# A change to a kernel

A Trainium2 kernel in raw Bass. Each change is traced through the code before it is run; then its result is given, and at the end why.

## The inputs

From the reference program:

~~~python
D_MODEL = 1024
BATCH = 1
SEQ = 256
DEPTH = 2
N_MIXERS = 2
N_RG_LAYERS = (DEPTH + 1) // 2
N_NSA_LAYERS = DEPTH // 2
RMS_EPS = 1e-6
D_FF = 4 * D_MODEL
D_RNN = D_MODEL
RG_BLOCKS = 4
RG_BLOCK_W = D_RNN // RG_BLOCKS
CONV_W = 4
RG_C = 8.0
N_HEADS = 16
HEAD_DIM = D_MODEL // N_HEADS
N_KV_GROUPS = 4
HEADS_PER_GROUP = N_HEADS // N_KV_GROUPS
CMP_LEN = 32
CMP_STRIDE = 16
CMP_RATIO = CMP_LEN // CMP_STRIDE
SLC_LEN = 64
N_SELECT = 16
WINDOW = 512
Q_BLOCK = 128
Q_COLS = N_HEADS * HEAD_DIM
KV_COLS = N_KV_GROUPS * HEAD_DIM
GATE_COLS = 3 * N_HEADS
NSA_IN_COLS = Q_COLS + 6 * KV_COLS + GATE_COLS
ALIBI_MAX = 8.0
NEG_INF = -1e30
FORCE_BONUS = 1e4
CHUNK = 64
N_A = DEPTH // 2
N_B = DEPTH - N_A
ALPHA = (2.0 * DEPTH) ** 0.25
BETA = (8.0 * DEPTH) ** -0.25
A_HEAD_DIM = 64
A_HEADS = D_MODEL // A_HEAD_DIM
LORA_W = 64
LORA_A = 64
LORA_G = 128
GN_EPS = 64e-5
B_HEAD_DIM = 64
B_HEADS = D_MODEL // (2 * B_HEAD_DIM)
SUBLN_EPS = 1e-5
REL_BUCKETS = 32
REL_MAX_DIST = 128
def setup_inputs(seed=0):
    out = dict(first_inputs(seed))
    for name, value in second_inputs(seed + 1).items():
        if name != "x":
            out[name + "_2"] = value
    return out
def setup_inputs(seed=0):
    import zlib
    import numpy as np
    out = dict(_drawn_inputs(seed))
    spreads = {}
    factors = {'norm_mix': 4.052,
     'norm_final': 2.861,
     'rg_b_a': 8.0,
     'rg_b_x': 8.0,
     'nsa_b_gate': 51.377,
     'nsa_pe_k': 60.474,
     'nsa_pe_v': 39.862,
     'a_w1_2': 5.345,
     'a_w2_2': 5.247,
     'a_a0_2': 6.697,
     'a_lnx_g_2': 16.612,
     'a_lnx_b_2': 44.118,
     'b_lam_2': 3.976,
     'b_subln_g_2': 5.523,
     'norm_ffn': 3.864}
    for name, (base, spread) in spreads.items():
        noise = np.random.default_rng([zlib.crc32(name.encode()), seed]).standard_normal(out[name].shape)
        drawn = base * np.exp(spread * noise) if base else spread * noise
        out[name] = __import__('jax').numpy.asarray(drawn.astype(out[name].dtype))
    for name, factor in factors.items():
        out[name] = (out[name] * factor).astype(out[name].dtype)
    return out
~~~

## The kernel

This version passes the check below. Parts that the changes do not touch are left out, as marked.

~~~python
import math
from contextlib import ExitStack
import concourse.bass as bass
import numpy as np
from concourse import mybir
P = 128
D = 1024
T = 256
NC = D // P
FF = 4 * D
TILE = 4096
RING = 3
# ... lines 13 to 28 left out
FBLOCKS = FF // 512
NORMS = 9
def _mlp_tiles(layer):
    return [f"{kind}{layer}_{b}" for b in range(FBLOCKS) for kind in ("up", "down")]
# ... lines 33 to 57 left out
CONST_COLS = [("dist", T), ("cmp_bias", 2 * 2 * 8 * NCMP), ("cmp_valid", 2), ("ident", P), ("mean_d", P),
# ... lines 59 to 67 left out
TURN, BANK, USE = {}, [], []
def _turns(name, n, first=None):
    TURN[name] = len(BANK)
    for i in range(n):
        b = (BANK[-1] + 1) % 8 if (first is None or i) and BANK else (first or 0)
        USE.append(BANK.count(b))
        BANK.append(b)
ACC, TR = {}, {}
def _norm_turns(i, order, transposes=True):
    ACC[i], TR[i] = {}, {}
    for j, half in enumerate(order):
        if j == 3 and transposes:
            for n in range(2):
                _turns(("tr", i, 0, n), 1, 4 + n)
                TR[i][(0, n)] = len(BANK) - 1
        _turns(("acc", i, half), 1, j)
        ACC[i][half] = len(BANK) - 1
    if transposes:
        for n in range(2):
            _turns(("tr", i, 1, n), 1, 6 + n)
            TR[i][(1, n)] = len(BANK) - 1
def _mlp_turns(layer):
    for b in range(FBLOCKS):
        _turns(("up", layer, b), 4, 4)
    _norm_turns(2 * layer + 2, [(0, 0), (0, 1), (1, 0), (1, 1)], layer < 3)
def _mixer_turns(layer):
    _norm_turns(2 * layer + 1, [(0, 0), (1, 0), (0, 1), (1, 1)])
_turns("first", 4, 4)
TR[0] = {(th, n): 2 * th + n for th in range(2) for n in range(2)}
# ... lines 97 to 148 left out
def build(nc, weights, params, consts, rows, heads, t5, x_in, out):
# ... lines 150 to 156 left out
    with ctx:
# ... lines 158 to 162 left out
        work = sb("work", [P, 17, NC * T])
# ... lines 164 to 172 left out
        psum = ctx.enter_context(nc.psum_tensor("psum", [P, 8, 512], f32))
# ... lines 174 to 176 left out
        act_split = over("act_split", 4, [P, NC, 2, T])
        act_raw = work[:, 4:6, :].rearrange("p a f -> p (a f)").rearrange("p (c s t) -> p c s t", c=NC, s=2)
        JUNK, XN = 14, 15
        spread_at = (con_at + 4 * (T + 2 * 2 * 8 * NCMP + 2 - D)) // 32 * 32
        spread = nc.alloc_sbuf_tensor_at("spread", [16, D], f32, offset=spread_at)
        scales = work[:, 16, :].rearrange("p (r d) -> p r d", r=2)
# ... lines 183 to 188 stand in the diff
        xc_raw = work[:, 9:11, :].rearrange("p a f -> p (a f)").rearrange("p (c s t) -> p c s t", c=NC, s=2)
        NSA_Q = 6
        nsa_k = work[:, 7, 0:1024].rearrange("p (b c t) -> p b c t", b=2, c=2)
        nsa_v = work[:, 7, 1024:2048].rearrange("p (k b g d) -> p k b g d", k=2, b=2, g=4)
        nsa_bias = work[:, 8:10, :].rearrange("p a f -> p (a f)").rearrange("p (u k) -> p u k", u=16)
# ... lines 194 to 237 left out
        def sig(name):
            if name not in sems:
                sems[name] = ctx.enter_context(nc.semaphore(name))
            return sems[name]
        slot_full = [sig(f"slot_full{i}") for i in range(RING)]
        bank_filled = sig("bank_filled")
# ... lines 244 to 250 left out
        def cst(name, parts=slice(0, P)):
            at, w = CONST_AT[name]
            return con[parts, at:at + w]
# ... lines 254 to 259 left out
        def bank(q, n=512):
            return psum[:, BANK[q], 0:n]
        def bank2(q, a=2):
            return psum[:, BANK[q], :].rearrange("p (a t) -> p a t", a=a)
        def half(i):
            return slice(64 * i, 64 * i + 64)
        def xt(th, n):
            return x[:, th, 512 * n:512 * n + 512]
        def read_out(eng, q):
            eng.wait_ge(bank_taken[BANK[q]], USE[q] + 1)
# ... lines 270 to 276 stand in the diff
                    eng.wait_ge(sig("down_done"), (FBLOCKS - 1) * layer + b + 1)
                else:
                    eng.wait_ge(bank_filled, ACC[2 * layer + 2][(1, 1)] + 1)
            elif name == "rw_lora":
                eng.wait_ge(bank_filled, TURN["g_z"] + 4)
            else:
                turn, i = TURN_OF[name]
                eng.wait_ge(bank_filled, TURN[turn] + i + 1)
        class Count:
            def __init__(self, eng):
                self.eng, self.n, self.last = eng, {}, None
            def done(self, ins, name):
                self.n[name] = self.n.get(name, 0) + 1
                self.last = name
                ins.then_inc(sig(name), 1)
            def taken(self, ins, q):
                self.last = f"bank_taken{BANK[q]}"
                self.n[self.last] = USE[q] + 1
                ins.then_inc(bank_taken[BANK[q]], 1)
            def settle(self):
                self.eng.wait_ge(sig(self.last), self.n[self.last])
# ... lines 298 to 320 left out
        def _(pe):
            mm = nc.tensor.matmul
            def open_bank(q):
                if USE[q]:
                    pe.wait_ge(bank_taken[BANK[q]], USE[q])
            def idle(q, n):
                for _ in range(n):
                    mm(bank(q), zeros[:, :], view(zeros[:, 0:1], [[0, 512]]), start=True, stop=True)
# ... lines 329 to 332 left out
            def split_tile(name):
                return high[:, HIGH_SLOT[name], :], low[:, TILE_AT[name] % RING, :]
            def quarter_in(name, quarter):
                pe.wait_ge(weights_split, SPLIT_AT[name] + quarter + 1)
            def acts_in(norm, k):
                if k % 4 == 0:
                    for th in range(2):
                        read_out(pe, TR[norm][(th, k // 4)])
            def product(out, w_hi, w_lo, x_hi, x_lo, start, stop):
                mm(out, w_hi, x_hi, start=start, stop=False)
                mm(out, w_hi, x_lo, start=False, stop=False)
                return mm(out, w_lo, x_hi, start=False, stop=stop)
            def norm(i, th, warm=0, halves=(0, 1)):
                for n in halves:
                    q = TR[i][(th, n)]
                    open_bank(q)
                    if n == 0:
                        idle(q, warm)
                    pe.wait_ge(sig("normed"), 4 * i + 2 * th + n + 1)
                    for c in range(4):
                        at = 512 * n + P * c
                        src = x[:, th, at:at + P] if i >= 4 else buf(XN)[:, th * D + at:th * D + at + P]
                        last = nc.tensor.transpose(bank(q)[:, P * c:P * c + P], src, cst("ident"))
                    last.then_inc(bank_filled, 1)
            def project(name, q, src, ready=None, warm=0, beside=None):
                w_hi, w_lo = split_tile(name)
                for m in range(4):
                    if m % 2 == 0:
                        open_bank(q + m // 2)
                        if m == 0:
                            idle(q, warm)
                    for k in range(NC):
                        if m == 0 and k % 2 == 0:
                            quarter_in(name, k // 2)
# ... lines 367 to 369 left out
                        last = product(bank2(q + m // 2)[:, m % 2, :], w_hi[:, at:at + P], w_lo[:, at:at + P],
# ... lines 371 to 375 left out
            def project_whole(name, q, src, ready=None, warm=0):
                w = whole_tile(name)
                for m in range(4):
                    if m % 2 == 0:
                        open_bank(q + m // 2)
                        if m == 0:
                            idle(q, warm)
                    for k in range(NC):
                        if m == 0 and ready:
                            ready(k)
                        last = mm(bank2(q + m // 2)[:, m % 2, :], w[:, k * 512 + m * P:k * 512 + m * P + P],
# ... lines 387 to 389 left out
            def project_tokens(name, turns, src, ready=None, beside=None):
                w_hi, w_lo = split_tile(name)
                for th, q in enumerate(turns):
                    t = slice(P * th, P * th + P)
                    open_bank(q)
                    for k in range(NC):
                        if th == 0 and k % 2 == 0:
                            quarter_in(name, k // 2)
                        if ready:
                            ready(th, k)
                        f = slice(k * 512, k * 512 + 512)
                        mm(bank(q), src[:, k, 0, t], w_hi[:, f], start=(k == 0), stop=False)
                        mm(bank(q), src[:, k, 0, t], w_lo[:, f], start=False, stop=False)
                        last = mm(bank(q), src[:, k, 1, t], w_hi[:, f], start=False, stop=(k == NC - 1))
                        if beside:
                            beside(th, k)
                    last.then_inc(bank_filled, 1)
            def project_out(name, i, src, ready=None):
                def front(th, k):
                    if (th, k) == (1, 5):
                        norm(i, 0)
                for n in range(2):
                    project_tokens(f"{name}{n}", [ACC[i][(th, n)] for th in range(2)], src,
                                   ready if n == 0 else None, front if n else None)
            def first_half(ready):
                def once(th, k):
                    if th == 0:
                        ready(k)
                return once
            def mlp(layer, warm):
# ... lines 420 to 438 stand in the diff
                        last.then_inc(bank_filled, 1)
                    name = f"down{layer}_{b}"
                    w_hi, w_lo = split_tile(name)
                    def down(m, th, n, pairs, start, stop):
                        for i, (a, w) in enumerate(pairs):
                            f = slice(m * D + n * 512, m * D + n * 512 + 512)
                            last = mm(bank(acc[(th, n)]), up_split[:, m, a, P * th:P * th + P], w[:, f],
# ... lines 446 to 460 stand in the diff
                            for n in range(2):
# ... lines 462 to 468 stand in the diff
                                last.then_inc(bank_filled, 1)
            pe.wait_ge(sig("zeroed"), 1)
            pe.wait_ge(sig("consts_in"), 16)
            norm(0, 0)
            norm(0, 1)
            project("rg_x0", TURN["rg_x0"], act_split, lambda k: acts_in(0, k), warm=8)
# ... lines 475 to 477 left out
            open_bank(q)
            mm(psum[0:8, BANK[q], 0:384], col("rel_bias", 0, 8)[0:32, :], t5_onehot,
               start=True, stop=True).then_inc(bank_filled, 1)
            project("rg_x1", TURN["rg_x1"], act_split)
            w_hi, w_lo = split_tile("rg_gates")
            for quarter in range(4):
                quarter_in("rg_gates", quarter)
            for blk in range(4):
                pe.wait_ge(sig("xc_split"), blk + 1)
                for g in range(2):
                    q = TURN["rg_gates"] + 2 * blk + g
                    open_bank(q)
                    for m in range(2):
                        for k in range(2):
                            at = ((g * 4 + blk) * 2 + k) * 256 + m * P
                            last = product(bank2(q)[:, m, :], w_hi[:, at:at + P], w_lo[:, at:at + P],
                                           xc_split[:, 2 * blk + k, 0, :], xc_split[:, 2 * blk + k, 1, :],
                                           k == 0, k == 1)
                    last.then_inc(bank_filled, 1)
            project("rg_y0", TURN["rg_y"], act_split)
            project("rg_y1", TURN["rg_y"] + 2, act_split)
            def hy_in(k):
# ... lines 500 to 507 stand in the diff
                        read_out(pe, TR[i][(th, k // 4)])
                return ready
            def second_norm(i):
                def beside(th, k):
                    if (th, k) in ((0, 5), (0, 6)):
                        norm(i, 1, halves=(k - 5,))
                return beside
            project_tokens("nsa_v", [TURN["v"], TURN["v"] + 1], act_split, first_values(2), second_norm(2))
            project("nsa_c", TURN["c_in"], act_split)
            q = TURN["lam"]
            open_bank(q)
            pe.wait_ge(sig("lam_prod"), 1)
            mm(bank(q, 2), cst("mean_d", slice(0, 64)), small[0:64, SM_LAM:SM_LAM + 2],
               start=True, stop=True).then_inc(bank_filled, 1)
            project("nsa_q0", TURN["q"], act_split)
            w_cmp = whole_tile("nsa_w1")
            hid = TURN["c_hid"]
            open_bank(hid)
# ... lines 526 to 535 left out
            project("nsa_q1", TURN["q"] + 2, act_split, beside=lambda step: step < 31 and compress(step))
            compress(31).then_inc(bank_filled, 1)
            q = TURN["gate"]
            open_bank(q)
            pe.wait_ge(sig("gate_split"), 1)
            for k in range(NC):
                f = slice(k * 48, k * 48 + 48)
                last = product(psum[0:48, BANK[q], 0:T], gate_split[:, 0, f], gate_split[:, 1, f],
                               act_split[:, k, 0, :], act_split[:, k, 1, :], k == 0, k == NC - 1)
# ... lines 545 to 547 left out
            open_bank(q)
# ... lines 549 to 552 left out
            for hf in range(2):
                q = TURN["c_v"] + hf
                open_bank(q)
# ... lines 556 to 562 left out
            for hf in range(2):
                open_bank(c_scores + hf)
            def beside_keys(step):
                if step == 10:
                    q = TURN["gate_t"]
                    open_bank(q)
                    read_out(pe, TURN["gate"])
                    for th in range(2):
                        last = nc.tensor.transpose(bank(q)[:, th * 48:th * 48 + 48], gate_rows[:, th * P:th * P + P],
                                                   cst("ident", slice(0, 48))[:, 0:48])
# ... lines 573 to 583 left out
            project("nsa_k", TURN["k"], act_split, beside=lambda step: step < 31 and beside_keys(step))
            for last in beside_keys(31):
                last.then_inc(bank_filled, 1)
            def nsa_scores(j):
                for th in range(2):
                    turns = [TURN[("score", j)] + 2 * th + hf for hf in range(2)]
                    for q in turns:
                        open_bank(q)
# ... lines 592 to 598 left out
            def compressed_transposes():
                pe.wait_ge(sig("c_probs"), 1)
                for hf in range(2):
                    q = TURN["c_pT"] + hf
                    open_bank(q)
                    for c in range(2):
                        for th in range(2):
                            last = nc.tensor.transpose(
                                bank(q)[:, (c * 2 + th) * P:(c * 2 + th) * P + P],
                                c_p[:, hf, th, 4 * c:4 * c + 4, :].rearrange("p a b -> p (a b)"), cst("ident"))
                    last.then_inc(bank_filled, 1)
            def nsa_transposes(j):
                for hf in range(2):
                    u = 2 * j + hf
                    pe.wait_ge(sig("probs_scaled"), 2 * u + 2)
                    for br in range(2):
                        q = TURN[("pT", j)] + 2 * hf + br
                        open_bank(q)
                        for at, th, kb in ((0, 0, 0), (1, 1, 0), (2, 1, 1)):
                            last = nc.tensor.transpose(bank(q)[:, at * P:at * P + P],
                                                       nsa_s[:, u % 6, th, br, kb * P:kb * P + P], cst("ident"))
                        last.then_inc(bank_filled, 1)
            def nsa_values(j):
                c, i = j // 4, j % 4
                q = TURN[("pv", j)]
                open_bank(q)
# ... lines 625 to 648 left out
                        read_out(pe, TURN["c_pT"] + i)
                if 2 <= j <= 9:
                    nsa_transposes(j - 2)
                if j >= 3:
                    nsa_values(j - 3)
# ... lines 654 to 661 stand in the diff
                open_bank(q)
                for k in range(NC):
                    last = mm(psum[out_rows, BANK[q], 0:T], w[:, at + k * n:at + k * n + n], src[:, k, :],
                              start=(k == 0), stop=(k == NC - 1))
                last.then_inc(bank_filled, 1)
            def lora_down(q0, w, at, rows, hid, hid_turn):
                read_out(pe, hid_turn)
                for m in range(NC):
                    q = q0 + m // 2
                    if m % 2 == 0:
                        open_bank(q)
                    last = mm(bank2(q)[:, m % 2, :], w[rows, at + m * P:at + m * P + P], hid,
# ... lines 674 to 676 left out
            def head_sums(q0, src, ready=None, counts=None):
                for i in range(4):
# ... lines 679 to 681 left out
                    open_bank(q)
                    mm(bank(q), cst("mean_head"), src[:, i * 512:i * 512 + 512],
                       start=True, stop=True).then_inc(bank_filled, 1)
            def head_rows(q, src, ready, counts):
                open_bank(q)
                for c in range(NC):
                    if c % 2 == 0:
                        pe.wait_ge(sig(ready), counts[c // 2])
                    last = mm(psum[0:16, BANK[q], 0:T], cst("head")[:, 14 - 2 * c:30 - 2 * c], src[:, c, :],
                              start=(c == 0), stop=(c == NC - 1))
                last.then_inc(bank_filled, 1)
            def head_spread(q0):
                for c in range(NC):
                    q = q0 + c // 2
                    if c % 2 == 0:
                        open_bank(q)
                    last = mm(bank2(q)[:, c % 2, :], spread[:, c * P:c * P + P], head_rstd, start=True, stop=True)
                    if c % 2:
                        last.then_inc(bank_filled, 1)
            def per_unit(q, c0, fn, width):
                open_bank(q)
# ... lines 703 to 714 left out
            open_bank(TURN["w_k"])
            idle(TURN["w_k"], 20)
# ... lines 717 to 719 left out
            lora_up(TURN["w_h"], w, 0, 64, slice(0, 64), chunks(RW_MIX_W), 2)
            lora_up(TURN["a_h"], w, 512, 64, slice(64, 128), chunks(RW_MIX_A), 3)
            lora_up(TURN["g_h"], w, 1024, 128, slice(0, 128), chunks(RW_MIX_G), 4)
            lora_down(TURN["w_z"], w, 2048, slice(0, 64), lora_h[0:64, 0, :], TURN["w_h"])
            lora_down(TURN["a_z"], w, 2048, slice(64, 128), lora_h[64:128, 0, :], TURN["a_h"])
            head_rows(TURN["kk"], chunks(RW_TMP), "kk_sq", [1, 1, 2, 2])
            lora_down(TURN["g_z"], w, 3072, slice(0, 128), lora_h[:, 1, :], TURN["g_h"])
# ... lines 727 to 735 left out
            project("rw_r0", TURN["w_r"], act_split, r_in)
            project("rw_r1", TURN["w_r"] + 2, act_split)
# ... lines 738 to 740 left out
            def swap(src):
                return lambda hf, c, tc: (src[hf, c, tc * CH:tc * CH + CH], cst("diag")[hf, :])
# ... lines 743 to 788 left out
            for tc in range(NT):
# ... lines 790 to 792 left out
                def heads(q, terms):
                    open_bank(q)
# ... lines 795 to 814 left out
            head_rows(TURN["gn_v"], chunks(RW_TMP2), "gn_sq", [1, 2, 3, 4])
            open_bank(TURN["gn_b"])
            idle(TURN["gn_b"], 8)
            pe.wait_ge(sig("gn_rstd"), 1)
            head_spread(TURN["gn_b"])
            def y_in(k):
# ... lines 821 to 828 stand in the diff
            project("da_q0", TURN["da_q"], act_split)
            project("da_q1", TURN["da_q"] + 2, act_split)
            project("da_k0", TURN["da_k"], act_split)
            project("da_k1", TURN["da_k"] + 2, act_split)
            pe.wait_ge(sig("bias_in"), 32)
            for i in range(6):
                q = TURN["bias"] + i
                open_bank(q)
                mm(bank(q), cst("flip"), buf(11, 2)[:, 512 * i:512 * i + 512],
# ... lines 838 to 842 left out
            for u in range(12):
                if u < 8:
                    for sub in range(2):
                        q = TURN[("dscore", u)] + sub
                        open_bank(q)
# ... lines 848 to 851 left out
                if 2 <= u <= 9:
                    v = u - 2
                    q = TURN[("dpT", v)]
                    open_bank(q)
                    idle(q, 22 if v == 0 else 6)
                    pe.wait_ge(sig("da_mixed"), v + 1)
                    for at in range(3):
                        last = nc.tensor.transpose(bank(q)[:, at * P:at * P + P],
                                                   da_s[:, v % 4, 0, at * P:at * P + P], cst("ident"))
                    last.then_inc(bank_filled, 1)
                if 3 <= u <= 10:
# ... lines 863 to 865 left out
                    open_bank(q)
# ... lines 867 to 871 left out
                if u >= 5 and u % 2 == 1:
                    i = (u - 5) // 2
                    q = TURN[("subln", i)]
                    pe.wait_ge(sig("da_sq"), i + 1)
                    open_bank(q)
                    mm(bank(q), cst("mean_d"), buf(DA_SQ)[:, i * 512:i * 512 + 512],
                       start=True, stop=True).then_inc(bank_filled, 1)
            def o_in(k):
# ... lines 880 to 887 stand in the diff
            done, settle, taken = own.done, own.settle, own.taken
            A = nc.scalar.activation
            def filled(q):
                act.wait_ge(bank_filled, q + 1)
            def split(name, quarters=range(4)):
                n = TILE_AT[name]
                for quarter in quarters:
                    if quarter == 0:
                        act.wait_ge(slot_full[n % RING], 16 * (n // RING + 1))
                        if PAIR_BEFORE[name]:
                            tile_done(act, PAIR_BEFORE[name])
                    f = slice(1024 * quarter, 1024 * quarter + 1024)
                    A(high[:, HIGH_SLOT[name], f], ring[:, n % RING, f], ACT.Copy).then_inc(weights_high, 1)
# ... lines 901 to 913 left out
            def acts_high(i, th, n):
                q = TR[i][(th, n)]
                filled(q)
                done(A(act_split[:, 4 * n:4 * n + 4, 0, P * th:P * th + P], bank2(q, 4), ACT.Copy), "acts_high")
            def norm(i, next_tile=None):
                def out(th):
                    for n in range(2):
                        if i == 4:
                            q = TR[4][(th, n)]
                            filled(q)
                            taken(A(chunks(RW_X8)[:, 4 * n:4 * n + 4, P * th:P * th + P], bank2(q, 4), ACT.Copy), q)
                        elif i < 8:
                            acts_high(i, th, n)
                if i == 0:
                    for th in range(2):
                        for n in range(2):
                            square(i, th, n)
                    root(i, 0)
                    out(0)
                    root(i, 1)
                    out(1)
                    return
                order = sorted(ACC[i], key=lambda tn: ACC[i][tn])
                for half in order[0:2]:
                    if i < 5:
                        square(i, *half)
                if next_tile:
                    split(next_tile)
                if i < 5 and order[2] == (0, 1):
                    square(i, 0, 1)
                root(i, 0)
                if i < 5 and order[2] == (1, 0):
                    square(i, 1, 0)
                out(0)
                if i < 5:
                    square(i, 1, 1)
# ... lines 950 to 962 stand in the diff
                    elif next_tile:
                        split(next_tile)
            def values_high(dst, src, i, ready, name):
                act.wait_ge(sig(ready), i + 1)
                done(A(dst[:, 2 * i:2 * i + 2, 0, :], src[:, 2 * i:2 * i + 2, 1, :], ACT.Copy), name)
            norm(0)
# ... lines 969 to 973 left out
            def conv_in(i):
                q = TURN[f"rg_x{i // 2}"] + i % 2
                filled(q)
                taken(A(rg_xp[:, 2 * i:2 * i + 2, 3:3 + T], bank2(q), ACT.Copy), q)
            def xc_high(i):
                act.wait_ge(sig("conv_done"), i + 1)
                done(A(xc_split[:, 2 * i:2 * i + 2, 0, :], chunks(RG_XC)[:, 2 * i:2 * i + 2, :], ACT.Copy), "xc_high")
# ... lines 981 to 984 left out
            taken(A(tv_rows[0:8, :], psum[0:8, BANK[q], 0:384], ACT.Copy), q)
# ... lines 986 to 994 left out
            for blk in range(4):
                for g, (dst, bias) in enumerate(((RG_R, "b_a"), (RG_I, "b_x"))):
                    q = TURN["rg_gates"] + 2 * blk + g
                    filled(q)
                    for m in range(2):
                        c = 2 * blk + m
                        ins = A(chunks(dst)[:, c, :], bank2(q)[:, m, :], ACT.Sigmoid, bias=col(bias, c))
# ... lines 1002 to 1016 left out
            for i in range(3):
                q = TURN["rg_y"] + i
                filled(q)
                taken(A(chunks(RG_Y)[:, 2 * i:2 * i + 2, :], bank2(q), ACT.Gelu_apprx_tanh), q)
# ... lines 1021 to 1024 left out
            taken(A(chunks(RG_Y)[:, 6:8, :], bank2(q), ACT.Gelu_apprx_tanh), q)
# ... lines 1026 to 1028 left out
            norm(1, "up0_0")
            mlp(0, "nsa_v")
            norm(2)
            split("nsa_c")
            w_gate = col("w_gate", 0, 8 * 48)
            done(A(gate_split[:, 0, :], w_gate, ACT.Copy), "gate_high")
            for i in range(2):
                q = TURN["v"] + i
                filled(q)
                taken(A(nsa_v[:, i, :, :, :].rearrange("p b g d -> p (b g d)"), bank(q), ACT.Copy), q)
            split("nsa_q0")
            for kv in range(2):
                q = TURN["c_in"] + kv
                filled(q)
                taken(A(c_in[:, kv, :, :], bank2(q), ACT.Copy), q)
# ... lines 1044 to 1047 left out
            def queries(i):
                q = TURN["q"] + i
                filled(q)
                taken(A(chunks(NSA_Q)[:, 2 * i:2 * i + 2, :], bank2(q), ACT.Copy, scale=DH ** -0.5), q)
# ... lines 1052 to 1065 left out
            for i in range(2):
                q = TURN["k"] + i
                filled(q)
                taken(A(nsa_k[:, i, :, :], bank2(q), ACT.Copy), q)
            for j in range(12):
                if j >= 4:
                    q = TURN[("pv", j - 4)]
                    filled(q)
                    done(A(act_split[:, j - 4, 0, :], bank(q, T), ACT.Copy), "heads_high")
# ... lines 1075 to 1087 left out
                if j == 2:
                    for i in range(2):
                        q = TURN["c_pT"] + i
                        filled(q)
                        taken(A(c_pT[:, i, :, :].rearrange("p c t -> p (c t)"), bank(q), ACT.Copy), q)
# ... lines 1093 to 1095 left out
            norm(3, "up1_0")
            mlp(1, None)
            norm(4)
            for i in range(4):
                q = TURN["w_k"] + i
                filled(q)
                taken(A(chunks(RW_K)[:, 2 * i:2 * i + 2, :], bank2(q), ACT.Copy), q)
# ... lines 1103 to 1107 left out
            taken(A(lora_h[64:128, 0, :], psum[64:128, BANK[q], 0:T], ACT.Copy), q)
# ... lines 1109 to 1115 left out
            def sigmoids(name, dst, bias):
                for c in range(NC):
                    q = TURN[name] + c // 2
                    filled(q)
                    ins = A(chunks(dst)[:, c, :], bank2(q)[:, c % 2, :], ACT.Sigmoid, bias=col(bias, c))
# ... lines 1121 to 1123 left out
            for i in range(4):
                values_high(act_split, act_raw, i, "r_raw", "r_high")
# ... lines 1126 to 1130 left out
            for i in range(4):
                q = TURN["g_z"] + i
                filled(q)
                taken(A(chunks(RW_G)[:, 2 * i:2 * i + 2, :], bank2(q), ACT.Copy), q)
# ... lines 1135 to 1142 left out
            def receptance(i):
                q = TURN["w_r"] + i
                filled(q)
                taken(A(chunks(RW_R)[:, 2 * i:2 * i + 2, :], bank2(q), ACT.Copy), q)
# ... lines 1147 to 1157 left out
            for name, dst in (("vt", RW_VT), ("bt", RW_BT), ("kt", RW_KT)):
                for i in range(4):
                    q = TURN[name] + i
                    filled(q)
                    taken(A(buf(dst)[:, i * 512:i * 512 + 512], bank(q), ACT.Copy), q)
            for l in range(1, LEVELS):
                for i in range(4):
                    q = TURN[("inv_t", l)] + i
                    filled(q)
                    taken(A(buf(RW_T1)[:, i * 512:i * 512 + 512], bank(q), ACT.Copy), q)
                if l < 5:
                    split("rw_o0", [l - 1])
            for tc in range(NT):
                q = TURN[("wkv", tc)]
                filled(q)
                taken(A(rw_g.rearrange("p c i -> p (c i)"), bank(q), ACT.Copy), q)
                filled(q + 1)
                taken(A(rw_u.rearrange("p c i -> p (c i)"), bank(q + 1), ACT.Copy), q + 1)
                filled(q + 2)
                taken(A(chunks(RW_YO)[:, :, tc * CH:tc * CH + CH],
                       bank(q + 2).rearrange("p (c i) -> p c i", c=NC), ACT.Copy), q + 2)
            for i in range(4):
                s = slice(i * 512, i * 512 + 512)
# ... lines 1181 to 1184 left out
            for i in range(4):
                values_high(act_split, act_raw, i, "y_raw", "y_high")
            split("rw_o1")
            norm(5, "up2_0")
            mlp(2, "da_v0")
            norm(6)
            split("da_v1")
            def feature_major(name, dst, i, scale=1.0):
                q = TURN[name] + i
                filled(q)
                taken(A(chunks(dst)[:, 2 * i:2 * i + 2, :], bank2(q), ACT.Copy, scale=scale), q)
            for i in range(4):
                q = TURN["da_v"] + i
                filled(q)
                taken(A(da_v[:, i % 2, (i // 2) * 512:(i // 2) * 512 + 512], bank(q), ACT.Copy), q)
# ... lines 1200 to 1212 left out
            for u in range(14):
# ... lines 1214 to 1222 left out
                if 2 <= u <= 9:
# ... lines 1224 to 1228 left out
                    taken(A(da_pT[:, v % 2, :], bank(q, 384), ACT.Copy), q)
                if 3 <= u <= 10:
# ... lines 1231 to 1233 left out
                    taken(A(chunks(DA_O)[:, v, :], bank(q, T), ACT.Copy), q)
                    if v % 2:
                        settle()
                        s = slice((v - 1) * T, (v + 1) * T)
# ... lines 1238 to 1242 left out
                if u >= 8 and u % 2 == 0:
                    values_high(act_split, act_raw, (u - 8) // 2, "o_raw", "o_high")
            values_high(act_split, act_raw, 3, "o_raw", "o_high")
            split("da_o1")
            norm(7, "up3_0")
            mlp(3, None)
            norm(8)
        @block.vector
        def _(dve):
# ... lines 1252 to 1254 left out
            def filled(q):
                dve.wait_ge(bank_filled, q + 1)
            def step(ins):
                done(ins, "vector_step")
            def split(name, quarters=range(4)):
                n = TILE_AT[name]
                for quarter in quarters:
                    dve.wait_ge(weights_high, SPLIT_AT[name] + quarter + 1)
                    f = slice(1024 * quarter, 1024 * quarter + 1024)
                    V.tensor_tensor(low[:, n % RING, f], ring[:, n % RING, f],
                                    high[:, HIGH_SLOT[name], f].bitcast(f32), ALU.subtract).then_inc(weights_split, 1)
# ... lines 1266 to 1277 left out
            def stats(i, th):
# ... lines 1279 to 1289 left out
                if i >= 5:
                    for n in range(2):
                        step(V.scalar_tensor_tensor(xt(th, n), xt(th, n), stat(i, th, 12),
                                                    scales[:, 0, 512 * n:512 * n + 512], ALU.subtract, ALU.mult))
            def apply(i, th):
                dve.wait_ge(sig("norm_rstd"), 2 * i + th + 1)
                for n in range(2):
                    f = slice(512 * n, 512 * n + 512)
# ... lines 1298 to 1306 left out
            def acts_low(i, th, n):
                q = TR[i][(th, n)]
                dve.wait_ge(sig("acts_high"), 4 * (i if i < 4 else i - 1) + 2 * th + n + 1)
                t, c = slice(P * th, P * th + P), slice(4 * n, 4 * n + 4)
                taken(V.tensor_tensor(act_split[:, c, 1, t], bank2(q, 4), act_split[:, c, 0, t].bitcast(f32),
                                      ALU.subtract), q)
            def norm(i, next_tile=None):
                if i == 0:
                    dve.wait_ge(sig("first_row_in"), 16)
                    stats(i, 0)
                    apply(i, 0)
                    stats(i, 1)
                    apply(i, 1)
                    for th in range(2):
                        for n in range(2):
                            acts_low(i, th, n)
                    return
                order = sorted(ACC[i], key=lambda tn: ACC[i][tn])
                for th, n in order[0:2]:
                    add_in(i, th, n)
                if next_tile:
                    split(next_tile)
                if order[2] == (0, 1):
                    add_in(i, 0, 1)
                dve.wait_ge(sig("rows_in"), 16 * i)
                stats(i, 0)
                apply(i, 0)
                if order[2] == (1, 0):
                    add_in(i, 1, 0)
                if i not in (4, 8):
                    acts_low(i, 0, 0)
                    acts_low(i, 0, 1)
                add_in(i, 1, 1)
                stats(i, 1)
                apply(i, 1)
                if i not in (4, 8):
# ... lines 1343 to 1353 stand in the diff
                        dve.wait_ge(sig("up_high"), at)
                        V.tensor_tensor(up_split[:, m, 1, :], up_sq[:, m, :], up_split[:, m, 0, :].bitcast(f32),
                                        ALU.subtract).then_inc(sig("up_split"), 1)
                    if b < FBLOCKS - 1:
                        split(f"up{layer}_{b + 1}")
                    elif next_tile:
                        split(next_tile)
            def values_low(dst, src, i, ready, name):
                dve.wait_ge(sig(ready), i + 1)
                c = slice(2 * i, 2 * i + 2)
                done(V.tensor_tensor(dst[:, c, 1, :], src[:, c, 1, :], dst[:, c, 0, :].bitcast(f32), ALU.subtract), name)
            done(V.memset(zeros[:, :], 0.0), "zeroed")
            done(V.memset(rg_xp[:, :, 0:3], 0.0), "conv_padded")
            norm(0)
# ... lines 1368 to 1413 left out
            def xc_low(i):
                dve.wait_ge(sig("xc_high"), i + 1)
                c = slice(2 * i, 2 * i + 2)
                done(V.tensor_tensor(xc_split[:, c, 1, :], chunks(RG_XC)[:, c, :], xc_split[:, c, 0, :].bitcast(f32),
                                     ALU.subtract), "xc_split")
# ... lines 1419 to 1429 left out
            for i in range(2):
                s = slice(i * 1024, i * 1024 + 1024)
# ... lines 1432 to 1440 left out
            for i in range(2):
                s = slice(i * 1024, i * 1024 + 1024)
# ... lines 1443 to 1450 left out
            def hy(i):
                read_out(dve, TURN["rg_y"] + i)
                c = slice(2 * i, 2 * i + 2)
# ... lines 1454 to 1467 left out
            norm(1, "up0_0")
            mlp(0, "nsa_v")
            norm(2)
            split("nsa_c")
            dve.wait_ge(sig("gate_high"), 1)
            done(V.tensor_tensor(gate_split[:, 1, :], col("w_gate", 0, 8 * 48), gate_split[:, 0, :].bitcast(f32),
                                 ALU.subtract), "gate_split")
# ... lines 1475 to 1486 left out
            step(V.tensor_tensor(nlam, small[:, SM_LAM + 1:SM_LAM + 2], small[:, SM_LAM:SM_LAM + 1], ALU.subtract))
# ... lines 1488 to 1494 left out
            for hf in range(2):
                q = TURN["c_v"] + hf
                filled(q)
                for i in range(4):
                    r = slice(32 * i, 32 * i + NCMP)
# ... lines 1500 to 1504 left out
            def logits(j):
                if j >= 3:
                    filled(TURN[("pT", j - 3)] + 3)
                elif j == 2:
                    dve.wait_ge(sig("c_probs"), 1)
                for th in range(2):
                    nk = P * (th + 1)
                    for hf in range(2):
# ... lines 1513 to 1515 left out
                        for br in range(2):
                            at = SM_MAX + (u % 6) * 4 + th * 2 + br
                            ins = V.tensor_tensor_reduce(nsa_s[:, u % 6, th, br, 0:nk], bank2(q)[:, br, 0:nk],
# ... lines 1519 to 1532 left out
            def compressed_logits():
                for hf in range(2):
# ... lines 1535 to 1537 left out
                    taken(V.tensor_tensor(s, bank(q, 256).rearrange("p (a n) -> p a n", n=16)[:, :, 0:NCMP],
                                          cst("cmp_bias").rearrange("p (h a n) -> p h a n", h=2, n=NCMP)[:, hf, :, :],
# ... lines 1540 to 1912 left out
        for th in range(2):
# ... lines 1914 to 1986 left out
    for layer in range(DEPTH):
# ... lines 1988 to 2005 left out
~~~

## The check

Each version is built for the chip and then run in the instruction-level simulator with its race detector on. The run must end, and the outputs must be finite and agree with the reference within bounds. A version can fail by a data race, a semaphore race, a deadlock, NaN or inf, wrong values, a read of memory that it has not written, or a refusal by the build. The simulator fills memory that was never written with NaN and refuses most reads of bytes that still belong to an earlier tile.

## Change 1, to the kernel above

~~~diff
--- before.py
+++ after.py
@@ -183,6 +183,8 @@
         up_split = over("up_split", 6, [P, 4, 2, T])
         up_relu = work[:, 7, 0:1024].rearrange("p (m t) -> p m t", m=4)
         up_sq = work[:, 7, 1024:2048].rearrange("p (m t) -> p m t", m=4)
+        up_relu_tokens = work[:, 7, 0:1024].rearrange("p (h f) -> p h f", h=2)
+        up_sq_tokens = work[:, 7, 1024:2048].rearrange("p (h f) -> p h f", h=2)
         RG_H, RG_XC, RG_R, RG_I, RG_A, RG_U, RG_Y = 6, 8, 11, 12, 13, 14, 15
         rg_xp = work[:, 6:8, :].rearrange("p a f -> p (a f)")[:, 0:NC * (T + 3)].rearrange("p (c t) -> p c t", c=NC)
         xc_split = over("xc_split", 9, [P, NC, 2, T])
@@ -270,7 +272,7 @@
         def tile_done(eng, name):
             if name[0:2] == "up":
                 layer, b = name[2:].split("_")
-                eng.wait_ge(bank_filled, TURN[("up", int(layer), int(b))] + 4)
+                eng.wait_ge(bank_filled, TURN[("up", int(layer), int(b))] + (4 if int(b) else 3))
             elif name[0:4] == "down":
                 layer, b = (int(i) for i in name[4:].split("_"))
                 if b < FBLOCKS - 1:
@@ -420,19 +422,38 @@
                 acc = ACC[2 * layer + 2]
                 for half in acc:
                     open_bank(acc[half])
+                i = 2 * layer + 1
+                first = TURN[("up", layer, 0)]
+                def first_transposes(th):
+                    q = first + 1 + 2 * th
+                    open_bank(q)
+                    pe.wait_ge(sig("first_squared"), 2 * layer + th + 1)
+                    for m in range(4):
+                        last = nc.tensor.transpose(bank(q)[:, P * m:P * m + P], up_sq_tokens[:, th, P * m:P * m + P],
+                                                   cst("ident"))
+                    last.then_inc(bank_filled, 1)
+                def first_ready(th, k):
+                    if k % 4 == 0:
+                        read_out(pe, TR[i][(th, k // 4)])
+                def first_beside(th, k):
+                    at = k - (5 if layer < 2 else 6)
+                    if th == 0 and at in (0, 1):
+                        norm(i, 1, halves=(at,))
+                    if (th, k) == (1, 4):
+                        first_transposes(0)
+                open_bank(first)
+                idle(first, warm)
+                project_tokens(f"up{layer}_0", [first, first + 2], act_split, first_ready, first_beside)
                 for b in range(FBLOCKS):
                     name = f"up{layer}_{b}"
-                    w_hi, w_lo = split_tile(name)
-                    for m in range(4):
+                    if b:
+                        w_hi, w_lo = split_tile(name)
+                    for m in range(4 if b else 0):
                         q = TURN[("up", layer, b)] + m
                         open_bank(q)
-                        if b == 0 and m == 0:
-                            idle(q, warm)
                         for k in range(NC):
                             if m == 0 and k % 2 == 0:
                                 quarter_in(name, k // 2)
-                                if b == 0:
-                                    acts_in(2 * layer + 1, k)
                             at = k * 512 + m * P
                             last = product(bank(q, T), w_hi[:, at:at + P], w_lo[:, at:at + P],
                                            act_split[:, k, 0, :], act_split[:, k, 1, :], k == 0, k == NC - 1)
@@ -446,15 +467,26 @@
                                       start=start and i == 0, stop=stop and i == len(pairs) - 1,
                                       skip_group_check=True)
                         return last
-                    if b < FBLOCKS - 1:
+                    if b == 0:
+                        for th in range(2):
+                            read_out(pe, first + 1 + 2 * th)
+                            for m in range(4):
+                                if th == 0:
+                                    quarter_in(name, m)
+                                for a, w in ((0, w_hi), (0, w_lo), (1, w_hi)):
+                                    for n in range(2):
+                                        last = down(m, th, n, [(a, w)], m == 0 and a == 0 and w is w_hi, False)
+                                if (th, m) == (0, 1):
+                                    first_transposes(1)
+                        last.then_inc(sig("down_done"), 1)
+                    elif b < FBLOCKS - 1:
                         for m in range(4):
                             quarter_in(name, m)
-                            pe.wait_ge(sig("up_split"), 4 * FBLOCKS * layer + 4 * b + m + 1)
+                            pe.wait_ge(sig("up_split"), 4 * (FBLOCKS - 1) * layer + 4 * (b - 1) + m + 1)
                             for th in range(2):
                                 for a, w in ((0, w_hi), (0, w_lo), (1, w_hi)):
                                     for n in range(2):
-                                        last = down(m, th, n, [(a, w)], b == 0 and m == 0 and a == 0 and w is w_hi,
-                                                    False)
+                                        last = down(m, th, n, [(a, w)], False, False)
                         last.then_inc(sig("down_done"), 1)
                     else:
                         for th in range(2):
@@ -462,7 +494,7 @@
                                 for m in range(4):
                                     if th == 0 and n == 0:
                                         quarter_in(name, m)
-                                        pe.wait_ge(sig("up_split"), 4 * FBLOCKS * layer + 4 * b + m + 1)
+                                        pe.wait_ge(sig("up_split"), 4 * (FBLOCKS - 1) * layer + 4 * (b - 1) + m + 1)
                                     last = down(m, th, n, [(0, w_hi), (0, w_lo), (1, w_hi)], False, m == 3)
                                     if (th, n, m) == (1, 1, 1) and layer < 3:
                                         norm(2 * layer + 2, 0)
@@ -500,8 +532,7 @@
                 if k % 2 == 0:
                     pe.wait_ge(sig("hy_split"), k // 2 + 1)
             project_out("rg_o", 1, xc_split, first_half(hy_in))
-            norm(1, 1, 14)
-            mlp(0, 6)
+            mlp(0, 2)
             def first_values(i):
                 def ready(th, k):
                     if k % 4 == 0:
@@ -654,8 +685,7 @@
             def heads_in(k):
                 read_out(pe, TURN[("pv", k)])
             project_out("nsa_o", 3, act_split, first_half(heads_in))
-            norm(3, 1, 14)
-            mlp(1, 6)
+            mlp(1, 2)
             norm(4, 1, 12)
             def lora_up(q, w, at, n, out_rows, src, ready):
                 pe.wait_ge(sig("mixed"), 4 * ready)
@@ -821,8 +851,7 @@
                 if k % 2 == 0:
                     pe.wait_ge(sig("y_split"), k // 2 + 1)
             project_out("rw_o", 5, act_split, first_half(y_in))
-            norm(5, 1, 14)
-            mlp(2, 6)
+            mlp(2, 2)
             v = TURN["da_v"]
             project_tokens("da_v0", [v, v + 1], act_split, first_values(6), second_norm(6))
             project_tokens("da_v1", [v + 2, v + 3], act_split)
@@ -880,8 +909,7 @@
                 if k % 2 == 0:
                     pe.wait_ge(sig("o_split"), k // 2 + 1)
             project_out("da_o", 7, act_split, first_half(o_in))
-            norm(7, 1, 14)
-            mlp(3, 6)
+            mlp(3, 2)
         @block.scalar
         def _(act):
             own = Count(act)
@@ -950,13 +978,28 @@
                 root(i, 1)
                 out(1)
             def mlp(layer, next_tile):
-                for b in range(FBLOCKS):
+                def first_relu(th):
+                    q = TURN[("up", layer, 0)] + 2 * th
+                    filled(q)
+                    taken(A(up_relu_tokens[:, th, :], bank(q), ACT.Relu), q)
+                def first_high(th):
+                    q = TURN[("up", layer, 0)] + 1 + 2 * th
+                    filled(q)
+                    done(A(up_split[:, :, 0, P * th:P * th + P], bank2(q, 4), ACT.Copy), "first_high")
+                split(f"down{layer}_0")
+                first_relu(0)
+                first_high(0)
+                first_relu(1)
+                split(f"up{layer}_1", [0, 1])
+                first_high(1)
+                split(f"up{layer}_1", [2, 3])
+                for b in range(1, FBLOCKS):
                     for m in range(4):
                         split(f"down{layer}_{b}", [m])
                         q = TURN[("up", layer, b)] + m
                         filled(q)
                         taken(A(up_relu[:, m, :], bank(q, T), ACT.Relu), q)
-                        act.wait_ge(sig("up_squared"), 4 * FBLOCKS * layer + 4 * b + m + 1)
+                        act.wait_ge(sig("up_squared"), 4 * (FBLOCKS - 1) * layer + 4 * (b - 1) + m + 1)
                         A(up_split[:, m, 0, :], up_sq[:, m, :], ACT.Copy).then_inc(sig("up_high"), 1)
                     if b < FBLOCKS - 1:
                         split(f"up{layer}_{b + 1}")
@@ -1343,11 +1386,28 @@
                     acts_low(i, 1, 0)
                     acts_low(i, 1, 1)
             def mlp(layer, next_tile):
-                for b in range(FBLOCKS):
+                def first_square(th):
+                    read_out(dve, TURN[("up", layer, 0)] + 2 * th)
+                    r = up_relu_tokens[:, th, :]
+                    done(V.tensor_tensor(up_sq_tokens[:, th, :], r, r, ALU.mult), "first_squared")
+                def first_low(th):
+                    q = TURN[("up", layer, 0)] + 1 + 2 * th
+                    dve.wait_ge(sig("first_high"), 2 * layer + th + 1)
+                    t = slice(P * th, P * th + P)
+                    taken(V.tensor_tensor(up_split[:, :, 1, t], bank2(q, 4), up_split[:, :, 0, t].bitcast(f32),
+                                          ALU.subtract), q)
+                split(f"down{layer}_0")
+                first_square(0)
+                first_low(0)
+                first_square(1)
+                split(f"up{layer}_1", [0, 1])
+                first_low(1)
+                split(f"up{layer}_1", [2, 3])
+                for b in range(1, FBLOCKS):
                     for m in range(4):
                         split(f"down{layer}_{b}", [m])
                         q = TURN[("up", layer, b)] + m
-                        at = 4 * FBLOCKS * layer + 4 * b + m + 1
+                        at = 4 * (FBLOCKS - 1) * layer + 4 * (b - 1) + m + 1
                         read_out(dve, q)
                         V.tensor_tensor(up_sq[:, m, :], up_relu[:, m, :], up_relu[:, m, :],
                                         ALU.mult).then_inc(sig("up_squared"), 1)
~~~

### Trace

1. The diff, in order.
 - Two views of `work[:, 7]`: `up_relu_tokens` (floats 0:1024) and `up_sq_tokens` (1024:2048), each 2 x 512.
 - `tile_done` for `up*_0` waits for TURN+3 instead of +4.
 - PE `mlp`: block 0 becomes `project_tokens` into turns first and first+2, with transposes into first+1 and first+3. `norm(i, 1)` moves inside it.
 - PE down for b=0 waits with `read_out` instead of `up_split`; later blocks count 4*(FBLOCKS-1) per layer. The last block is recounted too.
 - Four call sites lose `norm(odd, 1, 14)` and pass warm=2.
 - ACT `mlp` gains `first_relu` and `first_high` (semaphore `first_high`), then loops from b=1.
 - DVE `mlp` gains `first_square` and `first_low` (semaphore `first_squared`), then loops from b=1.

2. Views. Block-0 relu writes [128 tokens, 512] at 512*th, and squares go to 1024+512*th; the slot ends at 2048. Both sides of each operation are [P, 512], within bounds.

3. Does `+ 3` free `up*_0` too early? Turn first+2 is filled by the last matmul of `project_tokens` for th=1, which takes `bank_filled` to first+3. After it only transposes and down products run, and they do not read the up tile. The Trainium skill says in its TensorE page that matmuls complete in program order, so every reader is done at that value. Closed.

4. `bank_filled` is one counter, so fills must come in turn order. Mixer turns end ..., tr(0,0), tr(0,1), acc(1,1), tr(1,0), tr(1,1), then up first..first+3. For layer 0 the PE stream gives tr(0,*) at (1,5) of the last `project_out`, then acc(1,1). Next come tr(1,0) after k=5 and tr(1,1) after k=6 of th=0, then first at the end of th=0. After that `first_transposes(0)` fills first+1 at (1,4), the end of th=1 fills first+2, and `first_transposes(1)` fills first+3 in down at (0,1). For layers 2 and 3 the halves fall at k=6 and 7, still before the end of th=0. The order holds.

5. Banks. `_turns(("up", layer, b), 4, 4)` gives 4, 5, 6, 7; TR halves use 4, 5 (th 0) and 6, 7 (th 1). Bank 4 accumulates while transposes enter 6 and 7. Bank 6 accumulates for th=1 while bank 5 takes transposes. No `first_mm` falls into another open group's bank. Each write has an `open_bank`: bank 4 waits for tr(0,0), 5 for tr(0,1), 6 for tr(1,0), 7 for tr(1,1), all taken by DVE `acts_low`. The idles write bank 4 after `open_bank(first)`. Each new turn is taken once: 4 and 6 by ACT relu, 5 and 7 by DVE low. So `USE` for b=1 is right.

6. Could PE block on work that lies behind it? `open_bank(acc[half])` now precedes `norm(i, 1)`. Bank 3's previous user is acc(1,1) of norm i, taken by `add_in(i, 1, 1)`. DVE reaches that after `acts_low(i, 0, *)`, which needs only tr(0,*), already filled. `norm(i, 1)` then waits for `normed`, reached by DVE through `stats` and `apply(i, 1)` with ACT's root; neither needs a later PE step.

7. Wait chain after that. ACT: `split(down_0)`, `first_relu(0)` (first filled), `first_high(0)`, `first_relu(1)`, quarters 0-1 of up_1, `first_high(1)`, quarters 2-3. DVE: `split(down_0)`, square(0), low(0), square(1), quarters 0-1, low(1), quarters 2-3.
 - PE at (1,4) needs square(0), which needs relu(0), which needs only first. No cycle.
 - ACT `first_high(0)` needs first+1, filled at (1,4).
 - ACT's split of up_1 waits, if its pair is up_0, for first+3, which relu(1) has already met. Its ring slot follows the tile three back, the mixer's last output tile, finished by PE. `PAIR_BEFORE`'s table is left out; the spacing is inferred from the two-tile pattern.
 - PE at (0,1) in down needs square(1), available without first+3.
 - PE th=1 needs low(1), which needs `first_high(1)`, which needs first+3, just issued. The chain ends.

8. Split counters. Tile order stays up_0, down_0, up_1, down_1, ...: up_0 inside `norm`, then down_0, then up_1 in quarters. From b=1 the loop splits down_b and then up_(b+1), so up_1 is not split twice. ACT and DVE agree, so `SPLIT_AT` remains valid.

9. Counts of `up_squared`, `up_high`, `up_split`: with FBLOCKS = 8 there are 28 increments each per layer. Layer 0, b=1, m=0 waits for 1; b=4, m=2 for 15; b=7, m=3 for 28; layer 1 begins at 29; layer 3's last is 112. Both PE waits, the ACT wait and DVE's `at` use this base. `down_done` gets one increment for b=0, after both th, then one for each b to 6: seven per layer, as `tile_done` expects. `first_squared` and `first_high` run 2*layer+th+1, two per layer.

10. Layout. `w_hi[:, k*512:+512]` has features m*128.. in the same place that `project` reads them, so the bank is [tokens, 512 features]. Transposing columns P*m gives feature-major [128, tokens of th], and `bank2(q, 4)` maps m to `up_split[:, m, a, P*th:+P]`, exactly down's stationary slice. Relu and square precede the transpose and are elementwise. High is rounded on ACT, and low is the bank minus high, after `first_high`.

11. Starts in down b=0: `m == 0 and a == 0 and w is w_hi` is true once per (th, n), each in its own acc bank, before any other product there. `w_hi` and `w_lo` are rebound to the down tile before this, unconditionally, so skipping the up binding leaves nothing undefined. Quarters are awaited during th=0 and cover th=1.

12. Overwrites. Is `work[:, 7]` still read when relu(0) writes it? `filled(first)` follows all earlier PE readers and the `normed` waits inside th=0, which order earlier DVE work. For b=1, `up_relu` is written after the b=1 fill, hence after PE waited for both squares, so DVE has finished reading the token relu. DVE's `up_sq` write follows that too, behind both transpose sets. `up_split` for b=1 is rewritten after a PE fill that follows every down_0 product.

13. `act_split` under th=0 products: `acts_high(i, 1, n)` and `acts_low` write columns 128:256, while th=0 reads 0:128. For th=1, `first_ready` waits for tr(1,0) at k=0 and tr(1,1) at k=4, taken after low is written, itself after high. For b≥1, PE has already passed those waits. Closed.

14. `bank_taken` has mixed incrementers: bank 5 goes DVE (TR), DVE (first+1), then ACT (b=1). Each successor follows a PE write behind `open_bank`, so no wait can be met by the wrong increment. Operands are legal: ACT and DVE read fp32 PSUM and write SBUF, the square has two SBUF inputs on the same partitions, and the transpose matches the fp32 form used for `x`. The left-out queues could hold another wait on a recounted semaphore; nothing printed shows one.

15. Weighing: no fault follows from the printed lines. The riskiest new access is ACT's write of up_1's high half while block 0 is still finishing. It closes with `(4 if int(b) else 3)`, since first+2 is filled by the last reader of up_0. The forecast is that the check is met.

Verdict before the run: it passes the check (chance of passing: 90 in 100).

### Result

The version failed with a data race.

~~~text
PsumBankConflict: PSUM bank conflict (core 0): Activation READ(psum) and the earlier PE WRITE(psum) both use PSUM bank 7, partitions 0-31, and nothing orders them: the earlier instruction is PE instruction #6316 and engine Activation is only synchronized with PE instructions through #6312.
Prior Instruction I-7498 :  PE Matmult out=[dt.float32@psum_set+3968:[[4096, 128], [1, 128]]] in=[dt.float32@con_set+738:[[2176, 128], [1, 128]], dt.float32@x_set+1920:[[2048, 128], [1, 128]]] start_tensor_calc=True stop_tensor_calc=True is_transpose=True tile_size=(128, 128) tile_position=(0, 0)  update:S[bank_filled]++1
Current Instruction I-11973 : ACT Activation wait:S[bank_filled]>=366 out=[dt.float32r@act_split_51_set+2176:[[4096, 128], [512, 4], [1, 128]]] in=[dt.float32@psum_set+3584:[[4096, 128], [1, 512]], 0, 1, 0] func=ActivationFunctionType.Copy  update:S[acts_high]++1
~~~

## Trying a fix

The PE write is the fourth transpose of `norm(i, 1, halves=(1,))`: `x_set+1920` is 1024+512+3*128, and `psum_set+3968` is in bank 7. It comes from `x`, so i is 5 or 7, layer 2 or 3. There `at = k - (5 if layer < 2 else 6)` issues it at k=7. `project_tokens` calls `beside` after the k=7 products, yet hangs its `bank_filled` increment on `last`, the product before the four transposes: likely #6312 before #6313-#6316. So turn `first` is counted ahead of tr(1,1), and ACT's `bank_filled>=366` passes one fill early. Step 4 missed this. The repair can issue both halves before the k=7 products. Using k=5 and 6 for every layer does so and leaves `project_tokens` alone; other printed `beside` hooks that fill a bank stop before the last product.

~~~diff
--- before.py
+++ after.py
@@ -437,5 +437,5 @@
                         read_out(pe, TR[i][(th, k // 4)])
                 def first_beside(th, k):
-                    at = k - (5 if layer < 2 else 6)
+                    at = k - 5
                     if th == 0 and at in (0, 1):
                         norm(i, 1, halves=(at,))
~~~

With the halves at k=5 and 6, tr(1,0) and tr(1,1) are issued before the product that carries the increment of `first`, so the fills follow the turns in layers 2 and 3 as they do in layers 0 and 1. No count or space changes, and the `normed` waits need no later PE step. The remaining risk is a second fault in layers 2 and 3 hidden by this one; layers 0 and 1 share the new code, which makes it small. Chance of passing: 92 in 100.

The patched version passed the check.

The run confirms that the reported conflict is gone and that no second fault hid behind it in layers 2 and 3; the patched version was not run on a chip. One inference in the try is too short: a source in `x` says only that i is at least 4, and norm 6 would fit it as well. Norm 6 is excluded because `second_norm` issues its halves at k=5 and 6, before the product that carries the increment, and norms 4 and 8 because they do not reach `acts_high`. The patch cures the fault. It gives up the one-step-later placement of both halves in those layers. Calling `beside` ahead of the last product in `project_tokens` is another place to mend, which no run tested.

## Why change 1 failed

The deciding rule comes from the code: one counter, `bank_filled`, names turns by the order of its increments, and each increment sits at the instruction that carries it. Before the change, `norm(5, 1, 14)` and `norm(7, 1, 14)` ran whole ahead of `mlp`, so no later turn could be counted before them. A chip would be exposed too (not run): the Trainium skill's PSUM page says a PE write meeting an ACT read in one bank and quadrant raises `PSUM_COLLISION` and mostly gives the reader wrong data.

The trace in hindsight. Step 4 went wrong. It says of layers 2 and 3 that "the halves fall at k=6 and 7, still before the end of th=0". It took the increment to sit where `last.then_inc(bank_filled, 1)` is written, at the end of the loop. Writing out the issue order for k=7 would have shown the slip: matmul with increment, four transposes, transpose increment. `_norm_turns` and `_turns(("up", layer, b), 4, 4)` demand the reverse.

Step 13 inherits the error, since it trusts tr(1,1) to be read and taken correctly. Step 14 tests only `bank_taken` for a wait met by the wrong increment and leaves out `bank_filled`. Step 15 then names the early release in `tile_done` as the riskiest access, although step 3 had already closed it. Its conclusion that no fault follows from the printed lines is false, since the order of the increments in layers 2 and 3 can be read from `first_beside` and `project_tokens`. For layers 0 and 1, with k=5 and 6, the order in step 4 is right, and the patched version uses it for every layer.

To carry over. When a callback issues counted work inside a loop whose own increment is attached afterwards to a saved instruction, place each increment at the instruction that carries it. Then compare that order with the turn numbers for every branch of the callback's condition, especially the last iteration.
